# A change to a kernel

A Trainium2 kernel in Tile for eight cores. Each change is traced through the code before it is run; then its result is given, and at the end why.

## The inputs

From the reference program:

~~~python
D_MODEL = 1024
BATCH = 1
SEQ = 512
DEPTH = 1
HEAD_DIM = 64
N_MOBA_HEADS = 6
N_SB_HEADS = 6
N_MEM_HEADS = 4
MOBA_WIDTH = N_MOBA_HEADS * HEAD_DIM
SB_WIDTH = N_SB_HEADS * HEAD_DIM
MEM_WIDTH = N_MEM_HEADS * HEAD_DIM
N_MEM = 256
MOBA_BLOCK = 256
MOBA_TOPK = 3
MOBA_QCHUNK = 64
SB_QBLOCK = 128
N_BUCKETS = 32
MAX_DISTANCE = 128
N_GROUPS = 4
EXPERTS_PER_GROUP = 8
N_EXPERTS = N_GROUPS * EXPERTS_PER_GROUP
EXPERT_TOPK = 2
D_EXPERT = 512
MOE_BLOCK = 256
N_BRANCH = 3
PROJ_WIDTH = 3 * MOBA_WIDTH + 3 * SB_WIDTH + MEM_WIDTH + N_BRANCH * D_MODEL
DEEPNORM_ALPHA = (2.0 * DEPTH) ** 0.25
DEEPNORM_BETA = (8.0 * DEPTH) ** -0.25
LN_EPS = 1e-5
NEG = -1e30
kernel_name = "hybrid_moba_stickbreak_memxattn_hiermoe_deepnorm"
_drawn_inputs = setup_float32
def setup_float32(seed: int = 0) -> dict:
    key = jax.random.key(0)
    ks = jax.random.split(key, 20)
    f32 = jnp.float32
    L, D = DEPTH, D_MODEL
    def nrm(k, shape, scale):
        return jax.random.normal(k, shape, f32) * scale
    return {
        "x": nrm(ks[0], (BATCH, SEQ, D), 1.0),
        "mem": nrm(ks[1], (BATCH, N_MEM, D), 1.0),
        "w_in": nrm(ks[2], (L, D, PROJ_WIDTH), D ** -0.5),
        "w_mem_kv": nrm(ks[3], (L, D, 2 * MEM_WIDTH), D ** -0.5),
        "rel_bias": nrm(ks[4], (N_BUCKETS, N_MOBA_HEADS), 0.5),
        "w_br_moba": nrm(ks[5], (L, MOBA_WIDTH, D), MOBA_WIDTH ** -0.5),
        "w_br_sb": nrm(ks[6], (L, SB_WIDTH, D), SB_WIDTH ** -0.5),
        "w_br_mem": nrm(ks[7], (L, MEM_WIDTH, D), MEM_WIDTH ** -0.5),
        "w_out": nrm(ks[8], (L, D, D), D ** -0.5 * DEEPNORM_BETA),
        "ln1_g": 1.0 + nrm(ks[9], (L, D), 0.02),
        "ln1_b": nrm(ks[10], (L, D), 0.02),
        "w_router_group": nrm(ks[11], (L, D, N_GROUPS), D ** -0.5),
        "b_router_group": nrm(ks[12], (L, N_GROUPS), 0.01),
        "w_router_expert": nrm(ks[13], (L, D, N_EXPERTS), D ** -0.5),
        "b_router_expert": nrm(ks[14], (L, N_EXPERTS), 0.01),
        "w_gate": nrm(ks[15], (L, N_EXPERTS, D, D_EXPERT), D ** -0.5),
        "w_up": nrm(ks[16], (L, N_EXPERTS, D, D_EXPERT), D ** -0.5),
        "w_down": nrm(ks[17], (L, N_EXPERTS, D_EXPERT, D), D_EXPERT ** -0.5 * DEEPNORM_BETA),
        "ln2_g": 1.0 + nrm(ks[18], (L, D), 0.02),
        "ln2_b": nrm(ks[19], (L, D), 0.02),
    }
def setup_float32(seed=0):
    import zlib
    import numpy as np
    out = dict(_drawn_inputs(seed))
    spreads = {}
    factors = {'b_router_group': 7.592, 'b_router_expert': 7.561, 'ln2_g': 2.913, 'ln2_b': 2.842}
    for name, (base, spread) in spreads.items():
        noise = np.random.default_rng([zlib.crc32(name.encode()), seed]).standard_normal(out[name].shape)
        drawn = base * np.exp(spread * noise) if base else spread * noise
        out[name] = __import__('jax').numpy.asarray(drawn.astype(out[name].dtype))
    for name, factor in factors.items():
        out[name] = (out[name] * factor).astype(out[name].dtype)
    return out
def setup_inputs():
    return {k: jnp.asarray(v).astype(jnp.bfloat16) for k, v in setup_float32(0).items()}
~~~

## The kernel

This version passes the check below. Parts that the changes do not touch are left out, as marked.

~~~python
import math
from contextlib import ExitStack
import numpy as np
import ml_dtypes
from concourse import mybir
import concourse.bass as bass
from concourse.libnrt import PhysicalAddress, get_dma_mask_from_physical, logical_to_physical_core_id
ds = bass.ds
BF = mybir.dt.bfloat16
F32 = mybir.dt.float32
U32 = mybir.dt.uint32
ALU = mybir.AluOpType
ACT = mybir.ActivationFunctionType
AX = mybir.AxisListType
ALPHA = 2.0 ** 0.25
EPS = 1e-5
NEG = -1e30
C = 64
GROUPS = [list(range(8))]
def input_shard_spec():
    ax = ("core_a", "core_b", "hbm")
    return {
        "w_gate": (None, ax, None, None),
        "w_up": (None, ax, None, None),
        "w_down": (None, ax, None, None),
    }
def _bucket(rel):
    rel = np.maximum(rel, 0)
    relf = np.maximum(rel, 1).astype(np.float32)
    large = 16 + (np.log(relf / np.float32(16)) / np.float32(math.log(8.0)) * np.float32(16)).astype(np.int32)
    return np.where(rel < 16, rel, np.minimum(large, 31))
def _onehot():
    m = np.arange(384)
    rel = m - 127
    oh = np.zeros((33, 384))
    oh[_bucket(rel), m] = (rel >= 0).astype(np.float32)
    oh[31, :] -= 1.0
    oh[32, :] = rel < 0
    return oh.astype(ml_dtypes.bfloat16)
def kernel(tc, ins, outs):
    nc = tc.nc
    oh_d = nc.inline_tensor(_onehot(), name="const_oh")
    with tc.sbuf_pool(name="wt", bufs=1) as wp, tc.psum_pool(name="ps", bufs=7) as pp, \
# ... lines 44 to 46 left out
        sp = es.enter_context(tc.sbuf_pool(name="early", bufs=1))
        def ps(name):
            return pp.tile([128, 512], F32, name=name, tag="ps")
        def psb(name):
            return pp.tile([128, 1024], BF, name=name, tag="ps")
        def after(ins, earlier):
            tc.add_manual_dep(ins.ins, earlier.ins.name,
                              mybir.DependencyInfo(mybir.DependencyClass.NoSync, mybir.DependencyReason.DATA), reason="order")
        def table(name, earlier):
            after(nc.scalar.preload_act_table_set(name), earlier)
        pid = nc.sync.partition_id()
# ... lines 58 to 62 left out
        dum = wp.tile([128, 512], BF, name="dum")
        nc.vector.memset(dum[:], 0.0)
        wps = wpp.tile([128, 512], F32, name="wps")
        def keep_busy(n, w=512, after=None):
            for _ in range(n):
                m = tc.keep_in_program_order(nc.tensor.matmul(wps[:, 0:w], dum[:, 0:128], dum[:, 0:w], start=True, stop=True))
                if after is not None:
                    tc.add_manual_dep(m.ins, after.ins.name,
                                      mybir.DependencyInfo(mybir.DependencyClass.Sync, mybir.DependencyReason.DATA), reason="paced")
                    after = None
        keep_busy(6)
        ca = wp.tile([128, 4, 128], BF, name="ca")
        cg = wp.tile([128, 2, 128], BF, name="cg")
        nc.gpsimd.memset(cg[:, 0, :], 1.0)
        IDN, ANT, NT, NEGM = (ca[:, i, :] for i in range(4))
        ONE, NO = cg[:, 0, :], cg[:, 1, :]
        cb = wp.tile([128, 224], BF, name="cb")
        US = cb[:, 0:128]
        IOT = cb[:, 128:192]
        IO32 = cb[0:64, 128:160]
        COLG = cb[0:64, 192:224]
        selh = wp.tile([2, 128], BF, name="selh")
        SELH = selh[:]
        def select(out, src, step, base, cm, op, fill=0.0):
            nc.gpsimd.affine_select(out=out, in_=src, pattern=[[step, 128]], compare_op=op, fill=fill, base=base, channel_multiplier=cm)
# ... lines 88 to 90 left out
        x = sp.tile([128, 4, 1024], BF, name="x", tag="x")
# ... lines 92 to 94 left out
        W = sp.tile([128, 8, 3, 2, 64], BF, name="W")
        WM = sp.tile([128, 8, 4, 64], BF, name="WM")
        rb = wp.tile([33, 1], BF, name="rb")
        nc.vector.memset(rb[32:33, :], NEG)
        oh = wp.tile([33, 384], BF, name="oh")
        BAND = wp.tile([128, 240], BF, name="band")
        PAIR = wp.tile([128, 128], F32, name="pair")
        IDF = wp.tile([128, 128], F32, name="idf")
        lnr = wp.tile([2, 4, 512], BF, name="lnr")
        WRe = wp.tile([128, 2, 4, 32], BF, name="WRe")
        WRg = wp.tile([128, 2, 4, 4], BF, name="WRg")
        gb = wp.tile([128, 2, 2, 4], BF, name="gb")
        BRb = wp.tile([1, 40], BF, name="BRb")
        nc.gpsimd.memset(BRb[:], NEG)
        EPSC = wp.tile([128, 1], F32, name="epsc")[:]
# ... lines 110 to 118 left out
        def few(n):
            for _ in range(min(n, len(small))):
                o, i = small.pop(0)
                nc.sync.dma_start(out=o, in_=i)
        def head_w(t, b):
            o = b * 1152 + t * 384
            nc.sync.dma_start(out=W[:, :, t, b, :],
                              in_=win[:, ds(hab * 64 + o, 64)].rearrange("(k p) c -> p k c", p=128))
# ... lines 127 to 134 left out
        mem = sp.tile([128, 2, 1024], BF, name="mem")
# ... lines 136 to 145 left out
        WG = sp.tile([128, 8, 384], BF, name="WG")
# ... lines 147 to 149 left out
        WBR = sp.tile([128, 8, 512], BF, name="WBR")
        wchain = []
        wq = []
        def wdma(out, in_):
            wq.append((out, in_))
        def release(n, after=None):
            for _ in range(min(n, len(wq))):
# ... lines 157 to 159 left out
                if after is not None:
                    tc.add_manual_dep(d.ins, after.ins.name, dep, reason="weight stream stage")
                    after = None
                if wchain:
                    tc.add_manual_dep(d.ins, wchain[-1].ins.name,
                                      mybir.DependencyInfo(mybir.DependencyClass.NoSync, mybir.DependencyReason.DATA),
                                      reason="weight stream order")
                if len(wchain) >= 4:
                    tc.add_manual_dep(d.ins, wchain[-4].ins.name, dep, reason="weight stream depth")
# ... lines 169 to 173 left out
        WO = sp.tile([128, 4, 1024], BF, name="WO")
        for q in range(4):
            wdma(WO[:, q, :], ins["w_out"][0, ds(hp + q * 128, 128), :])
        EW = []
        def load_expert(pool, e):
            g = pool.tile([128, 8, 512], BF, name=f"wg{e}")
            u = pool.tile([128, 8, 512], BF, name=f"wu{e}")
            d = pool.tile([128, 4, 1024], BF, name=f"wd{e}")
# ... lines 182 to 212 left out
        xT = sp.tile([128, 8, 512], BF, name="xT")
# ... lines 214 to 220 left out
        xo = sp.tile([128, 8, 4, 16], BF, name="xo")
# ... lines 222 to 228 left out
        nc.gpsimd.iota(IOT, pattern=[[1, 64]], base=0, channel_multiplier=0, allow_small_or_imprecise_dtypes=True)
        nc.gpsimd.iota(COLG, pattern=[[1, 4], [0, 8]], base=0, channel_multiplier=0, allow_small_or_imprecise_dtypes=True)
        select(SELH, ONE[0:2, :], 1, 0, -64, ALU.is_ge)
        select(SELH, SELH, -1, 63, 64, ALU.is_ge)
        nc.gpsimd.memset(BAND[:], 0.0)
        nc.gpsimd.tensor_copy(IDF[:], IDN)
        br_ps = ps("br_ps")
        nc.tensor.matmul(br_ps[0:1, 0:384], rb[:], oh[:], start=True, stop=True)
        brow = sp.tile([1, 384], BF, name="brow")
        nc.vector.tensor_copy(brow[:], br_ps[0:1, 0:384])
        H = sp.tile([128, 256], BF, name="H")
        bv = brow[:, 0:256]
        nc.scalar.dma_start(out=H[:], in_=bass.AP(bv.tensor, bv.offset, [list(bv.ap[0]), [1, 128], [1, 256]]))
        qT = sp.tile([128, 512], BF, name="qT")
        kTa = sp.tile([128, 512], BF, name="kTa")
        kTb = sp.tile([128, 512], BF, name="kTb")
        V = sp.tile([128, 4, 2, 64], BF, name="V")
        Vm = sp.tile([128, 2, 64], BF, name="Vm")
        qm = sp.tile([128, 512], BF, name="qm")
        km = sp.tile([128, 256], BF, name="km")
        nc.gpsimd.memset(kTa[64:128, :], 0.0)
        nc.gpsimd.memset(kTb[0:64, :], 0.0)
        p = ps("q")
        for k in range(8):
            nc.tensor.matmul(p[:], W[:, k, 0].rearrange("p a c -> p (a c)"), xT[:, k, :], start=(k == 0), stop=(k == 7))
        nc.vector.tensor_scalar(qT[:], p[:], 0.125, None, op0=ALU.mult)
        p = ps("k")
        for k in range(8):
# ... lines 257 to 260 left out
        def vproj(j):
            for k in range(8):
                nc.tensor.matmul(pv[:, j * 128:(j + 1) * 128], xT[:, k, j * 128:(j + 1) * 128],
                                 W[:, k, 2].rearrange("p a c -> p (a c)"), start=(k == 0), stop=(k == 7))
        vproj(0)
        zps = {}
        SPm = sp.tile([128, 4, 512], BF, name="SPm")
        AP = sp.tile([128, 2, 4, 512], BF, name="AP", tag="x")
        AT, Pa = AP[:, 0], AP[:, 1]
        for kc in (3, 2, 1, 0):
            w = 512 - 128 * kc
            z = ps(f"z{kc}")
            nc.tensor.matmul(z[:, 0:w], kTb[:, kc * 128:(kc + 1) * 128], qT[:, kc * 128:512], start=True, stop=False)
            nc.tensor.matmul(z[:, 0:128], IDN, NEGM, start=False, stop=True)
            sp_last = nc.scalar.activation(SPm[:, kc, 0:w], z[:, 0:w], ACT.Softplus)
            zps[kc] = z
        table("exp_and_others", sp_last)
        for j in range(1, 4):
            vproj(j)
        nc.vector.tensor_copy(V[:], pv[:].rearrange("p (j a c) -> p j a c", j=4, a=2))
        def gate(b):
            p = ps("g")
            for k in range(8):
                nc.tensor.matmul(p[:], WG[:, k, b * 128:(b + 1) * 128], xT[:, k, :], start=(k == 0), stop=(k == 7))
            last = nc.scalar.activation(GT[:, b, :, :].rearrange("p s (j t) -> p j s t", j=4),
                                        p[:].rearrange("p (j s t) -> p j s t", j=4, s=8), ACT.Tanh, scale=0.5)
            return last
        GT = sp.tile([128, 3, 8, 64], BF, name="GT")
        mx = sp.tile([128, 4], F32, name="mx")
        nmx = sp.tile([128, 4], F32, name="nmx")
        rs = sp.tile([128, 4], F32, name="rs")
        def moba_scores(qc):
            w = 128 * (qc + 1)
            s = ps("s")
            nc.tensor.matmul(s[:, 0:w], qT[:, qc * 128:(qc + 1) * 128], kTa[:, 0:w], start=True, stop=False)
            k0 = max(0, qc - 1)
            for kc in range(k0, qc + 1):
                nc.tensor.matmul(s[:, kc * 128:(kc + 1) * 128], H[:, (qc - kc) * 128:(qc - kc + 1) * 128], ANT,
                                 start=False, stop=(kc == qc))
            nc.vector.reduce_max(mx[:, qc:qc + 1], s[:, 0:w], axis=AX.X)
            nc.vector.tensor_scalar(nmx[:, qc:qc + 1], mx[:, qc:qc + 1], -1.0, None, op0=ALU.mult)
            nc.scalar.activation(Pa[:, qc, 0:w], s[:, 0:w], ACT.Exp, bias=nmx[:, qc:qc + 1], accum_out=rs[:, qc:qc + 1])
        def sb_sum(kc):
            w = 512 - 128 * kc
            z = zps[kc]
            for k2 in range(3, kc, -1):
                nc.tensor.matmul(z[:, (k2 - kc) * 128:w], NO, SPm[:, k2, 0:512 - 128 * k2], start=False, stop=False, skip_group_check=True)
            nc.tensor.matmul(z[:, 0:w], NT, SPm[:, kc, 0:w], start=False, stop=True, skip_group_check=True)
            nc.scalar.activation(AT[:, kc, 0:w], z[:, 0:w], ACT.Exp)
        moba_scores(3)
# ... lines 311 to 317 left out
        mT = sp.tile([128, 8, 256], BF, name="mT")
        for j in range(2):
# ... lines 320 to 323 left out
            nc.vector.tensor_copy(mT[:, :, j * 128:(j + 1) * 128], tv)
        nc.gpsimd.tensor_copy(WM[:, :, 2, :], WM[:, :, 1, :])
        p = ps("qm_ps")
        for k in range(4):
            for g in range(2):
                nc.tensor.matmul(p[g * 64:(g + 1) * 64, :], WM[:, g * 4 + k, 0, :], xT[:, g * 4 + k, :],
                                 start=(k == 0), stop=(k == 3))
        nc.vector.tensor_scalar(qm[:], p[:], 0.125, None, op0=ALU.mult)
        p = ps("km_ps")
        for k in range(8):
# ... lines 334 to 341 left out
        Yn = sp.tile([128, 4, 192], BF, name="Yn")
# ... lines 343 to 348 left out
        mm = sp.tile([128, 4], F32, name="mm")
        nmm = sp.tile([128, 4], F32, name="nmm")
        ms = sp.tile([128, 4], F32, name="ms")
        Pm = sp.tile([128, 4, 256], BF, name="Pm")
        for h2 in range(2):
            s = ps("sm")
            for q2 in range(2):
                qc = h2 * 2 + q2
                nc.tensor.matmul(s[:, q2 * 256:(q2 + 1) * 256], qm[:, qc * 128:(qc + 1) * 128], km[:], start=True, stop=True)
            nc.vector.reduce_max(mm[:, h2 * 2:h2 * 2 + 2], s[:].rearrange("p (a b) -> p a b", a=2), axis=AX.X)
            nc.vector.tensor_scalar(nmm[:, h2 * 2:h2 * 2 + 2], mm[:, h2 * 2:h2 * 2 + 2], -1.0, None, op0=ALU.mult)
            for q2 in range(2):
                qc = h2 * 2 + q2
                nc.scalar.activation(Pm[:, qc, :], s[:, q2 * 256:(q2 + 1) * 256], ACT.Exp, bias=nmm[:, qc:qc + 1],
                                     accum_out=ms[:, qc:qc + 1])
        PTa = sp.tile([128, 4, 512], BF, name="PTa")
        ya = ps("ya")
# ... lines 366 to 383 left out
        ra = sp.tile([128, 4], F32, name="ra")
        nc.vector.reciprocal(ra[:], rs[:])
        nc.vector.tensor_tensor(Yn[:, :, 0:64], ya[:, 0:256].rearrange("p (j c) -> p j c", j=4),
                                ra[:].unsqueeze(2).to_broadcast([128, 4, 64]), op=ALU.mult)
        PTm = sp.tile([128, 4, 2, 128], BF, name="PTm")
        t = psb("ptm")
# ... lines 390 to 399 left out
        rm = sp.tile([128, 4], F32, name="rm")
        nc.vector.reciprocal(rm[:], ms[:])
        ymi = nc.vector.tensor_tensor(Yn[:, :, 128:192], ym[:, 0:256].rearrange("p (j c) -> p j c", j=4),
                                rm[:].unsqueeze(2).to_broadcast([128, 4, 64]), op=ALU.mult)
        release(2, ymi)
        last_tanh = gate(2)
        Gr = sp.tile([128, 3, 4, 128], BF, name="Gr")
        Yr = sp.tile([128, 3, 8, 64], BF, name="Yr")
        PMs = sp.tile([128, 2, 256], F32, name="PMs")
        PR = sp.tile([128, 2, 256], F32, name="PR")
        def cores(arm):
            base = arm.logical - arm.logical % 8
            return arm.logical % 8, [logical_to_physical_core_id(base + q, arm.node_id_4) for q in range(8)]
        def masks(phys, q):
            m = [get_dma_mask_from_physical(phys[q], d) for d in phys]
            far = min(m, key=lambda v: bin(v).count("1"))
            return [v if v == far else v & ~far or v for v in m]
        def send(cc, arm, phys, sem, pieces, whole=False):
            q = arm.logical % 8
            m = [get_dma_mask_from_physical(phys[q], d) for d in phys] if whole else masks(phys, q)
            groups = {}
            for S, a, b in pieces:
                dst = PhysicalAddress.from_phys(phys[S], node_id=arm.node_id_4)
                groups.setdefault(m[S], []).append(([a], [bass.Dst(b, rid=dst.rid, pnc=dst.pnc, write_sem=sem.sem)]))
            cc.remote_dma_fused([bass.RemoteDMATransfer(dma_engine_mask=k, pieces=v) for k, v in groups.items()])
        def lanes(phys, q, r):
            return bin(masks(phys, q)[r]).count("1")
        mixcc = es_mix.enter_context(tc.collective(replica_groups=GROUPS, shared_outs=[Gr[:], Yr[:], PR[:]], sems=5))
        for arm in tc.SwitchCoreId([mybir.EngineType.Pool], n=128):
            r, phys = cores(arm)
            def send_y(t3, sem):
                send(mixcc, arm, phys, sem, [(S, Yn[T * 16:T * 16 + 16, j, t3 * 64:t3 * 64 + 64],
                                              Yr[w * 64 + j * 16:w * 64 + j * 16 + 16, t3, r, :])
                                             for S in range(8) for w, T in ((0, S ^ 1), (1, S)) for j in range(4)])
            def send_g(b):
                g = 3 * r + b
                send(mixcc, arm, phys, mixcc.sems[2], [(S, GT[:, b, T, :], Gr[:, g // 8, g % 4, w * 64:w * 64 + 64])
                                                       for S in range(g % 8 // 4, 8, 2) for w, T in ((0, S ^ 1), (1, S))])
# ... lines 438 to 446 left out
            mixcc.wait_inc(mixcc.sems[2], sum(lanes(phys, g // 3, r) for g in range(24) if g % 8 // 4 == r % 2), acquire=[Gr[:]])
        pace = tc.keep_in_program_order(nc.tensor.matmul(wps[:], dum[:, 0:128], dum[:], start=True, stop=True))
        release(7, pace)
        table("natural_log_exp_and_others", last_tanh)
        LN = wp.tile([128, 4, 512], BF, name="LN")
        def ln_rows(i, later=None):
            p = ps("lnp")
            nc.tensor.matmul(p[:], SELH, lnr[:, i, :], start=True, stop=True)
            c = nc.scalar.copy(LN[:, i, :], p[:])
            if later is not None:
                after(c, later)
        yT = sp.tile([128, 8, 128], BF, name="yT")
# ... lines 459 to 464 left out
        for i in range(2):
            nc.vector.tensor_scalar(yT[:, 4 * i:4 * i + 4], tp[i][:, 0:512].rearrange("p (i t) -> p i t", i=4), 0.5 / ALPHA, None,
                                    op0=ALU.mult)
        brp = []
        for i0, i1 in ((0, 3), (3, 6), (6, 8)):
# ... lines 470 to 476 left out
        WRb = sp.tile([128, 8, 40], BF, name="WRb")
        nc.gpsimd.memset(WRb[:], 0.0)
        nc.gpsimd.tensor_copy(WRb[:, :, 0:4], WRg[:].rearrange("p h k c -> p (h k) c"))
        nc.gpsimd.tensor_copy(WRb[:, :, 8:40], WRe[:].rearrange("p h k c -> p (h k) c"))
        WRx = wp.tile([128, 8, 40], F32, name="WRx")
        gcb = sp.tile([128, 2, 8, 64], BF, name="gcb")
        gbv = gb[:].rearrange("p i h k -> p i (h k)")
        nc.gpsimd.tensor_tensor(WRx[:], WRb[:], gbv[:, 0].unsqueeze(2).to_broadcast([128, 8, 40]), op=ALU.mult)
        for i in range(2):
            nc.gpsimd.tensor_copy(gcb[:, i], gbv[:, i].unsqueeze(2).to_broadcast([128, 8, 64]))
        p = ps("s12")
        nc.tensor.matmul(p[0:64, 40:80], ONE[0:1, 0:64], BRb[:], start=True, stop=False)
        for k in range(8):
            nc.tensor.matmul(p[0:64, 40:80], gcb[:, 1, k, :], WRb[:, k, :], start=False, stop=(k == 7))
        for k in range(8):
            nc.tensor.matmul(p[0:64, 0:40], gcb[:, 0, k, :], WRb[:, k, :], start=(k == 0), stop=(k == 7))
        S12 = wp.tile([64, 80], F32, name="S12")
        nc.scalar.copy(S12[:], p[0:64, 0:80])
        mg = sp.tile([128, 2, 4, 64], BF, name="mg")
        tb = sp.tile([128, 3, 2, 4, 64], BF, name="tb")
        Gv = Gr[:].rearrange("p b c (w t) -> p b w c t", w=2)
        def gated(b, w):
            tc.keep_in_program_order(nc.vector.scalar_tensor_tensor(
                tb[:, b, w], Gv[:, b, w], 1.0, brp[b][:, w], op0=ALU.add, op1=ALU.mult))
        def gsum(o, i0, i1):
            tc.keep_in_program_order(nc.vector.tensor_tensor(o, i0, i1, op=ALU.add))
        for w in range(2):
            gated(0, w)
# ... lines 505 to 508 left out
        def half_mix(w, mix, first):
            for c in range(4):
                for q in range(2):
                    for h in range(2):
                        o = h * 512 + q * 256
                        nc.tensor.matmul(mix[q][h * 64:(h + 1) * 64, 0:256], mg[:, w, c, :], WO[:, c, o:o + 256],
                                         start=(first and c == 0), stop=(c == 3), skip_group_check=True)
        mix = [ps("mix0"), ps("mix1")]
        for q in range(2):
            for h in range(2):
                for i in range(2):
                    nc.tensor.matmul(mix[q][h * 64:(h + 1) * 64, i * 128:i * 128 + 128],
                                     xo[:, h * 4 + q * 2 + i].rearrange("p j t -> p (j t)"), IDN, start=(i == 0), stop=False,
                                     skip_group_check=True)
        pm = [ps("pm0"), ps("pm1")]
        half_mix(0, pm, True)
        for q in range(2):
            pmi = nc.scalar.copy(PMs[:, q], pm[q][:, 0:256])
            if q == 0:
                pm0 = pmi
        ln_rows(0, pmi)
        ln_rows(1, pmi)
        half_mix(1, mix, False)
        for arm in tc.SwitchCoreId([mybir.EngineType.Pool], n=128):
            r, phys = cores(arm)
            for q in range(2):
                send(mixcc, arm, phys, mixcc.sems[3 + q], [(r ^ 1, PMs[:, q], PR[:, q])], whole=True)
            for q in range(2):
                mixcc.wait_inc(mixcc.sems[3 + q], bin(get_dma_mask_from_physical(phys[r ^ 1], phys[r])).count("1"), acquire=[PR[:, q]])
        es_mix.close()
        release(7, pm0)
        bsum = wp.tile([128, 16], F32, name="bsum")
        nc.vector.reduce_sum(bsum[:], IDF[:].rearrange("p (b c) -> p c b", b=8), axis=AX.X)
        nc.vector.tensor_copy(BAND[:, 112:128], bsum[:])
        nc.gpsimd.tensor_tensor(PAIR[:, 0:64], IDF[:, 0:64], IDF[:, 64:128], op=ALU.add)
        nc.gpsimd.tensor_scalar(PAIR[:, 64:128], PAIR[:, 0:64], 1.0 / 1024, None, op0=ALU.mult)
        nc.gpsimd.tensor_copy(PAIR[:, 0:64], PAIR[:, 64:128])
        IDR = wp.tile([128, 128], BF, name="idr")
        for h in range(2):
            c = slice(h * 64, h * 64 + 64)
            nc.gpsimd.tensor_copy(IDR[:, c].rearrange("p (a b t) -> p a b t", a=2, b=2),
                                  IDN[:, c].rearrange("p (b a t) -> p a b t", a=2, b=2))
        def ln_finish(sps):
            mo = wp.tile([128, 4], F32, name="mo", bufs=2)
            nc.vector.tensor_scalar(mo[:, 2:3], sps[:, 0:1], sps[:, 0:1], sps[:, 1:2], op0=ALU.mult, op1=ALU.subtract)
            tc.keep_in_program_order(nc.scalar.activation(mo[:, 2:3], mo[:, 2:3], ACT.Ln, scale=-1.0, bias=EPSC))
            nc.scalar.activation(mo[:, 3:4], mo[:, 2:3], ACT.Exp, scale=-0.5)
            return mo, sps[:, 0:1]
        mxs = wp.tile([128, 2, 256], F32, name="mxs")
        def ln_pair(m4):
            sps = ps("sps")
            for c in range(2):
                tc.keep_in_program_order(nc.tensor.matmul(sps[:, 0:2], PAIR[:], m4[:, c, :], start=(c == 0), stop=(c == 1)))
            return sps
        m4 = wp.tile([128, 2, 2], F32, name="m4", bufs=2)
        sq = wp.tile([128, 2, 256], F32, name="sq")
        mxf = mxs[:].rearrange("p q d -> p (q d)")
        for q in range(2):
            nc.vector.tensor_tensor_reduce(mxs[:, q], mix[q][:, 0:256], PR[:, q], 1.0, 0.0, op0=ALU.add, op1=ALU.add, accum_out=m4[:, q, 0:1])
            nc.scalar.activation(sq[:, q], mxs[:, q], ACT.Square, accum_out=m4[:, q, 1:2])
        rp = [ps("rp0"), ps("rp1")]
        for k in range(4):
            tc.keep_in_program_order(nc.tensor.transpose(rp[k // 2][:, (k % 2) * 128:(k % 2 + 1) * 128], mxf[:, k:512:4], IDF[:]))
        sps = ln_pair(m4)
        es.close()
        es = ExitStack()
        sp = es.enter_context(tc.sbuf_pool(name="late", bufs=1, reuse_waits="tile"))
        load_expert(sp, 3)
        rT = sp.tile([128, 4, 128], F32, name="rT")
# ... lines 578 to 584 left out
        x1b = sp.tile([128, 512], BF, name="x1b")
        x1l = sp.tile([128, 512], BF, name="x1l")
        mo, mean = ln_finish(sps)
        xr = sp.tile([128, 512], F32, name="xr")
        x1 = sp.tile([128, 512], F32, name="x1")
        L = sp.tile([64, 40], F32, name="L")
        ed0 = sp.tile([64, 1], F32, name="nr")[:]
        g8 = sp.tile([64, 8], F32, name="g8")
        gi8 = sp.tile([64, 8], U32, name="gi8")
        inorder = tc.keep_in_program_order
        inorder(nc.vector.scalar_tensor_tensor(xr[:], mxf, mean, LN[:, 0, :], op0=ALU.subtract, op1=ALU.mult))
        inorder(nc.vector.tensor_scalar(ed0, mo[0:64, 3:4], -1.0, None, op0=ALU.mult))
        inorder(nc.vector.scalar_tensor_tensor(x1b[:], xr[:], mo[:, 3:4], LN[:, 1, :], op0=ALU.mult, op1=ALU.add))
        inorder(nc.vector.scalar_tensor_tensor(L[:], S12[:, 0:40], mean[0:64], lg[0:64, 0:40], op0=ALU.mult, op1=ALU.subtract))
        inorder(nc.vector.scalar_tensor_tensor(L[:], L[:], ed0, S12[:, 40:80], op0=ALU.mult, op1=ALU.add))
        ev = inorder(nc.vector.max(g8[:], L[:, 0:8]))
        keep_busy(3, after=ev)
        inorder(nc.vector.max_index(gi8[:], g8[:], L[:, 0:8]))
        gf = sp.tile([64, 1], F32, name="gf")
        inorder(nc.vector.tensor_copy(gf[:], gi8[:, 0:1]))
        gd = sp.tile([64, 4], F32, name="gd")
        ge = sp.tile([64, 4], F32, name="ge")
        gs = sp.tile([64, 1], F32, name="gs")
        Lm = sp.tile([64, 32], F32, name="Lm")
        inorder(nc.vector.tensor_scalar(Lm[:], COLG, gf[:], NEG, op0=ALU.not_equal, op1=ALU.mult))
        inorder(nc.vector.tensor_scalar(gd[:], L[:, 0:4], g8[:, 0:1], None, op0=ALU.subtract))
        nc.scalar.activation(ge[:], gd[:], ACT.Exp, accum_out=gs[:])
        inorder(nc.vector.tensor_tensor(Lm[:], Lm[:], L[:, 8:40], op=ALU.add))
        e8 = sp.tile([64, 8], F32, name="e8")
        ei8 = sp.tile([64, 8], U32, name="ei8")
        ev = nc.vector.max(e8[:], Lm[:])
        keep_busy(4, after=ev)
        nc.vector.max_index(ei8[:], e8[:], Lm[:])
        ef = sp.tile([64, 2], F32, name="ef")
        ed = sp.tile([64, 4], F32, name="ed")
        nc.vector.tensor_tensor(ed[:, 0:1], e8[:, 1:2], e8[:, 0:1], op=ALU.subtract)
        last_exp = nc.scalar.activation(ed[:, 1:2], ed[:, 0:1], ACT.Exp)
        H1 = sp.tile([64, 32], F32, name="H1")
        H2 = sp.tile([64, 32], F32, name="H2")
        nc.vector.tensor_copy(ef[:], ei8[:, 0:2])
        nc.vector.tensor_scalar(H1[:], IO32, ef[:, 0:1], None, op0=ALU.is_equal)
        nc.vector.tensor_scalar(H2[:], IO32, ef[:, 1:2], None, op0=ALU.is_equal)
        h2i = nc.vector.scalar_tensor_tensor(ed[:, 2:3], ed[:, 1:2], 1.0, gs[:], op0=ALU.add, op1=ALU.mult)
        nc.vector.reciprocal(ed[:, 3:4], ed[:, 2:3])
        nc.vector.scalar_tensor_tensor(H2[:], H2[:], ed[:, 1:2], H1[:], op0=ALU.mult, op1=ALU.add)
        Gd = sp.tile([64, 32], F32, name="Gd")
        gdi = nc.vector.tensor_scalar(Gd[:], H2[:], ed[:, 3:4], None, op0=ALU.mult)
        release(100, h2i)
        ln_rows(2, last_exp)
        ln_rows(3, last_exp)
        keep_busy(2, after=gdi)
        G4 = sp.tile([128, 4, 4], F32, name="G4")
        Mk = sp.tile([128, 5, 4], BF, name="Mk")
        nc.gpsimd.memset(Mk[:, 4], 0.0)
        thr = sp.tile([1, 512 // C - 1], F32, name="thr")
        for i in range(512 // C - 1):
            nc.gpsimd.memset(thr[:, i:i + 1], float(C * (i + 1)))
        X1r = sp.tile([128, 4, 2, 512], BF, name="X1r")
        with tc.collective(replica_groups=GROUPS, shared_outs=[G4[:], X1r[:]], sems=2) as cc:
# ... lines 644 to 652 left out
            cc.wait_inc(sem, 64, acquire=[X1r[:]])
        table("silu_and_others", last_exp)
        nc.vector.tensor_scalar(Mk[:, 0:4], G4[:], 0.0, None, op0=ALU.is_gt)
        ps0 = sp.tile([128, 4, 4], F32, name="ps0")
        nc.vector.tensor_scalar(ps0[:], Mk[:, 0:4], -1e6, 1e6, op0=ALU.mult, op1=ALU.add)
        pos = ps("pos")
        nc.tensor.matmul(pos[:, 0:20], US, Mk[:].rearrange("p j e -> p (j e)"), start=True, stop=False, skip_group_check=True)
        for j in range(4):
            nc.tensor.matmul(pos[:, (j + 1) * 4:20], ONE, Mk[:, j, :].unsqueeze(1).to_broadcast([128, 4 - j, 4]),
                             start=False, stop=(j == 3), skip_group_check=True)
        keep_busy(2)
        keep_busy(1, 256)
        ps4 = sp.tile([128, 4, 4], F32, name="ps4")
        nc.vector.tensor_tensor(ps4[:], ps0[:], pos[:, 0:16].rearrange("p (j e) -> p j e", j=4), op=ALU.add)
        G4b = sp.tile([128, 4, 4], BF, name="G4b")
        nc.vector.tensor_copy(G4b[:], G4[:])
        P = sp.tile([128, 4, 4, C], BF, name="P")
        for e in range(4):
            lastP = nc.vector.tensor_tensor(P[:, :, e, :], IOT.unsqueeze(1).to_broadcast([128, 4, C]),
                                    ps4[:, :, e].unsqueeze(2).to_broadcast([128, 4, C]), op=ALU.is_equal)
        x1i = nc.vector.scalar_tensor_tensor(x1[:], xr[:], mo[:, 3:4], LN[:, 1, :], op0=ALU.mult, op1=ALU.add)
        nc.gpsimd.tensor_tensor(x1l[:], x1[:], x1b[:], op=ALU.subtract)
        tc.add_manual_dep(x1i.ins, lastP.ins.name, mybir.DependencyInfo(mybir.DependencyClass.NoSync, mybir.DependencyReason.DATA),
                          reason="after dispatch")
        cm = sp.tile([1, 1], F32, name="cm")
        nc.vector.reduce_max(cm[:], pos[0:1, 16:20], axis=AX.X)
        past = sp.tile([1, 512 // C - 1], F32, name="past")
        nc.vector.tensor_scalar(past[:], thr[:], cm[:], None, op0=ALU.is_lt)
        nrf = sp.tile([1, 1], F32, name="nrf")
        nc.vector.reduce_sum(nrf[:], past[:], axis=AX.X)
        nri = sp.tile([1, 1], mybir.dt.int32, name="nri")
        nc.vector.tensor_copy(nri[:], nrf[:])
        XG = sp.tile([128, 2, 8, 128], BF, name="XG")
        PT = sp.tile([128, 3, 4, 128], BF, name="PT")
        gsl = sp.tile([128, 3], F32, name="gsl")
        Ys = sp.tile([128, 2, 1024], BF, name="Ys")
        def dispatch(P):
            for pr in range(2):
# ... lines 691 to 706 left out
                for e in range(2):
                    for i in range(2) if pr else [e]:
                        nc.vector.tensor_scalar(gsl[i * 64:i * 64 + 64, pr + e * pr:pr + e * pr + 1], gp[e * 64:e * 64 + 64, e:e + 1],
                                                1.0 / ALPHA, None, op0=ALU.mult)
                for j in range(4):
                    nc.tensor.transpose(t[:, j * 128:(j + 1) * 128], P[:, j, 2 * pr:2 * pr + 2, :].rearrange("p e c -> p (e c)"), IDN)
                nc.vector.tensor_copy(PT[:, pr], t[:, 0:512].rearrange("p (j t) -> p j t", j=4))
                if pr:
                    for i in range(2):
                        nc.gpsimd.tensor_copy(PT[64 - i * 64:128 - i * 64, 2], PT[i * 64:i * 64 + 64, 1])
        dispatch(P)
        Part = sp.tile([128, 4, 1024], BF, name="Part")
        Rr = sp.tile([128, 4, 1024], BF, name="Rr")
        def gate_up(e, extra=None, pw=None):
            pw = pw or [ps("pg"), ps("pu")]
            paced = e == 3 and extra is None
            for w in range(2):
                p = pw[w]
                for i in range(32):
                    k, f = (i // 4, i % 4) if paced else (i % 8, i // 8)
                    nc.tensor.matmul(p[:, f * 64:f * 64 + 64], EW[e][w][:, k, f * 128:(f + 1) * 128],
                                     XG[:, e // 2, k, (e % 2) * 64:(e % 2) * 64 + 64],
                                     start=(i == 0 if paced else k == 0), stop=(k == 7), skip_group_check=True)
            sg = sp.tile([128, 256], F32, name="sg", bufs=2)
            a = nc.scalar.activation(sg[:], pw[0][:, 0:256], ACT.Silu)
            hh = sp.tile([128, 4, 64], BF, name="hh" if extra is None else "hhx", bufs=4)
            nc.vector.tensor_tensor(hh[:].rearrange("p f c -> p (f c)"), sg[:], pw[1][:, 0:256], op=ALU.mult)
            return hh, a
        pinned = [False]
        def pin(f):
            return (lambda *a, **k: tc.keep_in_program_order(f(*a, **k))) if pinned[0] else f
        def down(pr, hh, py, h):
            for f in range(4):
                for i in range(2):
                    nc.tensor.matmul(py[i * 64:i * 64 + 64, :], hh[i][:, f, :], EW[2 * pr + i][2][:, f, h * 512:(h + 1) * 512],
                                     start=(f == 0), stop=(f == 3), skip_group_check=True)
        def down2(hh, py, h):
            v = EW[2][2][:, :, h * 512:(h + 1) * 512].rearrange("p f (q a c) -> p f q a c", q=2, a=2)
            for f in range(4):
                for i in range(2):
                    nc.tensor.matmul(py[i * 64:i * 64 + 64, 0:256], hh[:, f, :], v[:, f, :, 1 - i, :],
                                     start=(f == 0), stop=(f == 3), skip_group_check=True)
            o = Ys[:, 1, h * 512:(h + 1) * 512].rearrange("p (q a c) -> p q a c", q=2, a=2)
            pv = py[:, 0:256].rearrange("p (q c) -> p q c", q=2)
            nc.scalar.activation(o[0:64, :, 1, :], pv[0:64], ACT.Copy, scale=gsl[0:64, 1:2])
            nc.vector.tensor_scalar(o[64:128, :, 0, :], pv[64:128], gsl[64:128, 1:2], None, op0=ALU.mult)
        def down3(hh, pys, q):
            t = slice(q * 128, q * 128 + 128)
            for f in range(4):
                for i in range(2):
                    pin(nc.tensor.matmul)(pys[i if q == 3 else q % 2][i * 64:i * 64 + 64, t], hh[:, f, :],
                                          EW[3][2][:, f, q * 256 + i * 128:q * 256 + i * 128 + 128],
                                          start=(f == 0), stop=(f == 3), skip_group_check=True)
            o = q * 256
            for i in range(2):
# ... lines 762 to 764 left out
                if b == 0:
                    nc.scalar.activation(d, pys[0][r, t], ACT.Copy, scale=gsl[r, 2:3])
                else:
                    nc.vector.tensor_scalar(d, pys[1][r, t], gsl[r, 2:3], None, op0=ALU.mult)
        def scale(pr, py, h):
            o = h * 512
            if pr:
                for i in range(2):
                    r = slice(i * 64, i * 64 + 64)
                    nc.scalar.activation(Ys[r, 1, o:o + 512], py[r, :], ACT.Copy, scale=gsl[r, 1 + i:2 + i])
            else:
                nc.scalar.activation(Ys[:, 0, o:o + 512], py[:], ACT.Copy, scale=gsl[:, 0:1])
        def back(pr, j, h, p):
            pin(nc.tensor.matmul)(p[:], PT[:, pr, j, :], Ys[:, pr, h * 512:(h + 1) * 512], start=(pr == 0), stop=(pr == 1),
                             skip_group_check=True)
        def overflow(nr):
            PartX = sp.tile([128, 4, 1024], BF, name="PartX")
            nc.gpsimd.memset(PartX[:], 0.0)
            psr = sp.tile([128, 4, 4], F32, name="psr")
            nc.vector.tensor_copy(psr[:], ps4[:])
            PX = sp.tile([128, 4, 4, C], BF, name="PX")
            with tc.For_i(0, nr):
                nc.vector.tensor_scalar(psr[:], psr[:], -float(C), None, op0=ALU.add)
                for e in range(4):
                    nc.vector.tensor_tensor(PX[:, :, e, :], IOT.unsqueeze(1).to_broadcast([128, 4, C]),
                                            psr[:, :, e].unsqueeze(2).to_broadcast([128, 4, C]), op=ALU.is_equal)
                dispatch(PX)
                for pr in range(2):
                    hx = [gate_up(2 * pr + i, True)[0] for i in range(2)]
                    for h in range(2):
                        py = ps("py")
                        down(pr, hx, py, h)
                        scale(pr, py, h)
                for j in range(4):
                    for h in range(2):
# ... lines 800 to 802 left out
                        o = PartX[:, j, h * 512:(h + 1) * 512]
                        nc.vector.tensor_tensor(o, a[:], o, op=ALU.add)
            return PartX
        def first(again=None):
            hh = [gate_up(e, again)[0] for e in range(3)]
            for h in range(2):
                py = ps("py")
                down(0, hh, py, h)
                scale(0, py, h)
            for h in range(2):
                down2(hh[2], ps("py"), h)
        first()
        y2 = sp.tile([128, 2, 256], BF, name="y2")
        warm = sp.tile([128, 2, 8], BF, name="warm")
        def combine(cc, PartX):
            cc.remote_dma_broadcast_einops(warm[:, 0, :], dum[:, 0:8], remote_sem=cc.sems[4], rearrange="R p S -> S p R")
            cc.wait_inc(cc.sems[4], 16, acquire=[warm[:, 0, :]])
            pys = [ps("py0"), wps]
            pw = [ps("pg"), ps("pu")]
            acc = [[ps("acc") for j in range(4)]]
            for j in range(4):
                back(0, j, 0, acc[0][j])
            X0 = sp.tile([128, 2, 512], F32, name="X0", bufs=2)
            for j in range(2):
                back(0, 2 * j + 1, 1, pys[j])
                if PartX is not None:
                    nc.vector.tensor_tensor(X0[:, j], pys[j][:], PartX[:, 2 * j + 1, 512:1024], op=ALU.add)
                elif j:
                    nc.vector.tensor_copy(X0[:, j], pys[j][:])
                else:
                    nc.scalar.copy(X0[:, j], pys[j][:])
            h3, last_silu = gate_up(3, pw=pw)
            table("natural_log_exp_and_others", last_silu)
            a1 = [ps("acc") for j in range(4)]
            acc.append([a1[1], a1[0], a1[2], a1[3]])
            pinned[0] = True
            back(0, 0, 1, acc[1][0])
            def evac(q, j):
                a = acc[q // 2][j][:, q % 2 * 256:q % 2 * 256 + 256]
                c = slice(q * 256, q * 256 + 256)
                if q >= 2 and j % 2:
                    nc.vector.tensor_tensor(Part[:, j, c], a, X0[:, j // 2, q % 2 * 256:q % 2 * 256 + 256], op=ALU.add)
                elif PartX is not None:
                    nc.vector.tensor_tensor(Part[:, j, c], a, PartX[:, j, c], op=ALU.add)
                elif q < 2 and j % 2:
                    nc.vector.tensor_copy(Part[:, j, c], a)
                else:
                    nc.scalar.copy(Part[:, j, c], a)
            esem = [cc.sems[i] for i in (0, 1, 2, 3, 10)]
            def gather(q):
                h, c = q // 2, slice(q % 2 * 256, q % 2 * 256 + 256)
                for j in range(4):
                    for i in range(2):
                        n = q % 2 * 256 + i * 128
                        pin(nc.tensor.matmul)(acc[h][j][:, n:n + 128], PT[:, 2 - i, j, :],
                                              Ys[:, 1, h * 512 + n:h * 512 + n + 128],
                                              start=(q >= 2 and j % 2 == 1), stop=True, skip_group_check=True)
                    evac(q, j)
                    if j % 2:
                        o = slice(q * 256, q * 256 + 256)
                        cc.remote_dma_broadcast_einops(Rr[:, j - 1:j + 1, o], Part[:, j - 1:j + 1, o],
                                                       remote_sem=esem[4 if q == 3 and j == 3 else q],
                                                       rearrange="R (S p) j d -> S (R p) j d")
            down3(h3, pys, 0)
            back(0, 2, 1, acc[1][2])
            down3(h3, pys, 1)
            gather(0)
            down3(h3, pys, 2)
            gather(1)
            down3(h3, pys, 3)
            gather(2)
            gather(3)
            zf = [ps("zf0"), ps("zf1")]
            for c in range(2):
                cs = slice(c * 256, c * 256 + 256)
                for i, xx in enumerate((x1b, x1l)):
                    for r in range(0, 128, 32):
                        pin(nc.tensor.matmul)(zf[c][r:r + 32, 0:256], IDR[:, r:r + 32], xx[:, cs], start=(i == 0), stop=False,
                                              skip_group_check=True, tile_position=(0, r))
            pinned[0] = False
            for q in range(4):
                o = slice(q * 256, q * 256 + 256)
                if q < 3:
                    cc.wait_inc(esem[q], 32, acquire=[Rr[:, :, o]])
                else:
                    cc.wait_inc(esem[3], 16, acquire=[Rr[:, 0:2, o]])
                    cc.wait_inc(esem[4], 16, acquire=[Rr[:, 2:4, o]])
            for h in range(2):
                for c in range(2):
                    for j in range(4):
                        o, r = 112 - j // 2 * 16, h * 64 + j % 2 * 32
                        nc.tensor.matmul(zf[c][r:r + 32, 0:256], BAND[:, o:o + 32], Rr[:, j, h * 512 + c * 256:h * 512 + c * 256 + 256],
                                         start=False, stop=(j >= 2), skip_group_check=True, tile_position=(0, r))
            m4 = wp.tile([128, 2, 2], F32, name="m4", bufs=2)
            zs = sp.tile([128, 2, 256], F32, name="zs")
            nc.scalar.activation(zs[:, 0], zf[0][:, 0:256], ACT.Copy, accum_out=m4[:, 0, 0:1])
            nc.vector.tensor_scalar(zs[:, 1], zf[1][:, 0:256], 1.0, 0.0, op0=ALU.mult, op1=ALU.add, accum_out=m4[:, 1, 0:1])
            nc.scalar.activation(sq[:, 0], zf[0][:, 0:256], ACT.Square, accum_out=m4[:, 0, 1:2])
            nc.vector.tensor_tensor_reduce(sq[:, 1], zs[:, 1], zs[:, 1], 1.0, 0.0, op0=ALU.mult, op1=ALU.add, accum_out=m4[:, 1, 1:2])
            sps = ln_pair(m4)
            mo2, mean2 = ln_finish(sps)
            xr2 = sp.tile([128, 2, 256], F32, name="xr2")
            for c in range(2):
                tc.keep_in_program_order(nc.vector.scalar_tensor_tensor(
                    xr2[:, c], zf[c][:, 0:256], mean2, LN[:, 2, c * 256:c * 256 + 256], op0=ALU.subtract, op1=ALU.mult))
                tc.keep_in_program_order(nc.vector.scalar_tensor_tensor(
                    y2[:, c], xr2[:, c], mo2[:, 3:4], LN[:, 3, c * 256:c * 256 + 256], op0=ALU.mult, op1=ALU.add))
        nr = nc.values_load(nri[0:1, 0:1], engines=mybir.ALL_ENGINES, min_val=0, max_val=512 // C - 1)
        Ft = sp.tile([128, 2, 2, 4, 256], BF, name="F")
        nc.gpsimd.memset(Ft[:], 0.0)
        F = Ft[:]
        with tc.collective(replica_groups=GROUPS, shared_outs=[Rr[:], warm[:], F], sems=11) as cc:
            with tc.If(nr > 0, preferred_fallthrough_block=False) as cmp:
                PartX = overflow(nr)
                dispatch(P)
                first(True)
                combine(cc, PartX)
            with cmp.Else():
                combine(cc, None)
            fsem = [cc.sems[i] for i in (5, 6, 8, 9)]
            cc.remote_dma_broadcast_einops(warm[:, 1, :], dum[:, 0:8], remote_sem=cc.sems[7], rearrange="R p S -> S p R")
            cc.wait_inc(cc.sems[7], 16, acquire=[warm[:, 1, :]])
            for arm in tc.SwitchCoreId([mybir.EngineType.Pool], n=128):
                r = arm.logical % 8
                base = arm.logical - r
                dst = PhysicalAddress.from_phys(logical_to_physical_core_id(base, arm.node_id_4), node_id=arm.node_id_4)
                mask = get_dma_mask_from_physical(arm.pa.phys, dst.phys)
                for c in range(2):
                    for h in range(2):
                        cc.remote_dma_fused([bass.RemoteDMATransfer(
                            dma_engine_mask=mask,
# ... lines 934 to 952 left out
~~~

## The check

Each version is built for the chip and then run in the instruction-level simulator with its race detector on. The run must end, and the outputs must be finite and agree with the reference within bounds. A version can fail by a data race, a semaphore race, a deadlock, NaN or inf, wrong values, a read of memory that it has not written, or a refusal by the build. The simulator fills memory that was never written with NaN and refuses most reads of bytes that still belong to an earlier tile. Tile gives a tile its slot at its first write; tiles of one tag take their slots in the order in which the code first writes them, while other ready work may be reordered; a deadlock over slots is found when the kernel is built. The race detector takes semaphore waits and drains, with what follows from them, as order. Queue order serves between TensorE's matmuls and transposes, except in the row-tile case below; on another engine it does not order a compute instruction's write after an earlier compute instruction's read, whatever the distance. It also counts as data races, when nothing orders them, two engines on one PSUM bank and 32-partition quadrant, reads included; two matmuls from different row tiles of one tiling mode into one bank and quadrant; and two Pool instructions in which different Q7 cores both read or both write the same 16 partitions, the cores being counted from each operand's start partition. A wait on an engine's compute instruction covers its earlier compute instructions. Most reads of SBUF or PSUM bytes last written under another tensor's name are refused, padding included.

## Change 1, to the kernel above

~~~diff
--- before.py
+++ after.py
@@ -543,6 +543,10 @@
         nc.gpsimd.tensor_tensor(PAIR[:, 0:64], IDF[:, 0:64], IDF[:, 64:128], op=ALU.add)
         nc.gpsimd.tensor_scalar(PAIR[:, 64:128], PAIR[:, 0:64], 1.0 / 1024, None, op0=ALU.mult)
         nc.gpsimd.tensor_copy(PAIR[:, 0:64], PAIR[:, 64:128])
+        SC = wp.tile([128, 3, 128], F32, name="pairs")
+        for i, f in enumerate((-1.0, 128.0, -128.0)):
+            nc.gpsimd.tensor_scalar(SC[:, i], PAIR[:], f, None, op0=ALU.mult)
+        NPAIR, P128, N128 = SC[:, 0], SC[:, 1], SC[:, 2]
         IDR = wp.tile([128, 128], BF, name="idr")
         for h in range(2):
             c = slice(h * 64, h * 64 + 64)
@@ -832,7 +836,6 @@
                 else:
                     nc.scalar.copy(X0[:, j], pys[j][:])
             h3, last_silu = gate_up(3, pw=pw)
-            table("natural_log_exp_and_others", last_silu)
             a1 = [ps("acc") for j in range(4)]
             acc.append([a1[1], a1[0], a1[2], a1[3]])
             pinned[0] = True
@@ -894,13 +897,24 @@
                         nc.tensor.matmul(zf[c][r:r + 32, 0:256], BAND[:, o:o + 32], Rr[:, j, h * 512 + c * 256:h * 512 + c * 256 + 256],
                                          start=False, stop=(j >= 2), skip_group_check=True, tile_position=(0, r))
             m4 = wp.tile([128, 2, 2], F32, name="m4", bufs=2)
-            zs = sp.tile([128, 2, 256], F32, name="zs")
-            nc.scalar.activation(zs[:, 0], zf[0][:, 0:256], ACT.Copy, accum_out=m4[:, 0, 0:1])
-            nc.vector.tensor_scalar(zs[:, 1], zf[1][:, 0:256], 1.0, 0.0, op0=ALU.mult, op1=ALU.add, accum_out=m4[:, 1, 0:1])
+            zs = sp.tile([128, 256], F32, name="zs")
+            nc.scalar.activation(zs[:], zf[0][:, 0:256], ACT.Copy, accum_out=m4[:, 0, 0:1])
             nc.scalar.activation(sq[:, 0], zf[0][:, 0:256], ACT.Square, accum_out=m4[:, 0, 1:2])
-            nc.vector.tensor_tensor_reduce(sq[:, 1], zs[:, 1], zs[:, 1], 1.0, 0.0, op0=ALU.mult, op1=ALU.add, accum_out=m4[:, 1, 1:2])
-            sps = ln_pair(m4)
-            mo2, mean2 = ln_finish(sps)
+            bn = sp.tile([128, 2, 3], F32, name="bn")
+            msq = sp.tile([128, 2], F32, name="msq")
+            nc.vector.bn_stats(bn[:].rearrange("p a b -> p (a b)"), zf[1][:, 0:256])
+            nc.vector.tensor_tensor(msq[:], bn[:, :, 1], bn[:, :, 1], op=ALU.mult)
+            sps = ps("sps")
+            terms = [(0, PAIR[:], m4[:, 0, 0:1]), (1, PAIR[:], m4[:, 0, 1:2]), (2, NPAIR, m4[:, 0, 0:1])]
+            terms += [(o, m, bn[:, i, 1:2]) for i in range(2) for o, m in ((0, P128), (2, N128))]
+            terms += [(1, PAIR[:], bn[:, i, 2:3]) for i in range(2)]
+            terms += [(1, P128, msq[:, i:i + 1]) for i in range(2)]
+            for i, (o, m, v) in enumerate(terms):
+                inorder(nc.tensor.matmul(sps[:, o:o + 1], m, v, start=(i == 0), stop=(i == len(terms) - 1), skip_group_check=True))
+            mo2 = wp.tile([128, 4], F32, name="mo", bufs=2)
+            mean2 = sps[:, 0:1]
+            inorder(nc.vector.tensor_scalar(mo2[:, 2:3], sps[:, 0:1], sps[:, 2:3], sps[:, 1:2], op0=ALU.mult, op1=ALU.add))
+            nc.gpsimd.tensor_scalar(mo2[:, 3:4], mo2[:, 2:3], EPS / ALPHA ** 2, -0.5, op0=ALU.add, op1=ALU.pow)
             xr2 = sp.tile([128, 2, 256], F32, name="xr2")
             for c in range(2):
                 tc.keep_in_program_order(nc.vector.scalar_tensor_tensor(
~~~

### Trace

1. The diff, hunk by hunk.
   - Hunk 1 adds `SC` in `wp`, [128,3,128] F32, 1536 bytes per partition, filled by three Pool `tensor_scalar` from `PAIR`.
   - Hunk 2 drops `table("natural_log_exp_and_others", last_silu)` in `combine`.
   - Hunk 3 shrinks `zs` to [128,256] and adds `bn` [128,2,3] and `msq` [128,2]. It replaces `ln_pair` with eleven-or-fewer one-column matmuls into `sps` columns 0 to 2, and Ln/Exp with a Pool `pow` into `mo2[:, 3:4]`.

2. `PAIR` contents. `PAIR[:, 0:64]` becomes IDF left plus IDF right, so the entry is 1 where p mod 64 equals the column. `PAIR[:, 64:128]` is that over 1024, and the last copy puts it back in 0:64. `SC[:, 0]` is then -1/1024, `SC[:, 1]` is 1/8 and `SC[:, 2]` is -1/8 at the pair entries. The reads of `PAIR[:]` cover both halves, each written before. All Pool operands start at partition 0, so core k meets its own partitions 16k to 16k+15 every time. The cross-core staleness that the Trainium skill (GPSIMD Engine Reference) describes needs partitions of a different core.

3. Does every term have the right weight? The list is:
   - i=0 (col 0, PAIR, sum of half 0);
   - i=1 (col 1, PAIR, squares of half 0);
   - i=2 (col 2, NPAIR, sum of half 0);
   - i=3..6 (col 0 P128 and col 2 N128, for the even and odd mean);
   - i=7,8 (col 1, PAIR, `bn[:, i, 2:3]`);
   - i=9,10 (col 1, P128, `msq`).

   That makes eleven. `bn_stats` over 256 values gives two triples, taken here as count, mean and count times variance of 128 values each. Sum of half 1 = 128(me+mo), over 1024 = 1/8 each, which is what P128 holds. Squares of half 1 = M2e + M2o + 128(me²+mo²), weights 1/1024 and 1/8, which match. The triple's layout is not stated by the Trainium skill. Were the third entry a plain variance, column 1 would be too small, so this stays a residual risk. The code treats it consistently as count times variance.

4. PSUM flags. `start=(i == 0)` falls only on column 0. The skill's PSUM page says such a matmul clears the bits of the whole 2 KiB bank on the written quadrants, here all four, since each lhsT has 128 columns. Term 1 then finds column 1 clear and overwrites. Term 2 does the same in column 2. Terms 3 to 10 accumulate on set bits. `inorder` holds them in sequence, so no column is added to before term 0 clears. Only term 10 (column 1) carries `stop`. Columns 0 and 2 are read without one, and last_mm acts as flag 0, while `skip_group_check=True` is set. The passing `z` tiles are likewise read over columns past 128 whose only matmul had `stop=False`. No stale column results.

5. Variance. `tensor_scalar(mo2[:, 2:3], sps[:, 0:1], sps[:, 2:3], sps[:, 1:2], mult, add)` gives mean·(-mean) + E[x²], positive. One tensor input comes from PSUM and two pointer scalars, both F32; the removed code had the same count of each. Then (var + EPS/ALPHA²)^-0.5. Is that the old epsilon? `EPSC` is filled in left-out lines. By algebra, z is (αx1 + moe)/α, because `gsl` carries 1/ALPHA and x1 enters unscaled, so the right epsilon is EPS/α². The exponent and both immediates are fine for fp32.

6. Could `pow` on Pool be refused? Its operands are `mo2` in SBUF, not PSUM, so the rule against Pool touching PSUM is kept; that rule also explains why the preceding subtraction is on Vector. Whether Pool carries `pow` is not stated by the skill. Nothing printed rules it out.

7. Reads of bytes never written. `m4[:, 0, 0:1]` and `m4[:, 0, 1:2]` come from the two ACT `accum_out`. `m4[:, 1]` and `sq[:, 1]` are no longer written here, and no term reads them. `bn` is written whole as [128,6]; `msq` reads `bn[:, :, 1]`, two values at step 3. `mean2 = sps[:, 0:1]` is written before the xr2 reads. `mo2[:, 3:4]` is written by Pool and read by the y2 instruction. `zs` is only written.

8. Bank sharing. `bn_stats` reads zf[1] on Vector; ACT reads zf[0] only. Later `scalar_tensor_tensor` on Vector reads zf[0] after ACT's two reads. Vector reaches it only behind `sps`, which depends on `m4` from both ACT instructions. `sps` is read by Vector alone, after term 10 through its column 1. One bank is requested at the same place in the `ps` order as before, so slot order is unchanged.

9. Tile slots. `mo` and `m4` keep their tag and `bufs=2`. The first norm's `mo` is last read by `x1i`, before the If. The two branches each write `bn`, `msq`, `zs`, as happened with the former `zs`. Does a Pool instruction in this place form a cycle? Pool's arrival waits for `Rr` come earlier and do not depend on `mo2`. The `sems[7]` wait lies after the If, whose instructions are scheduled as a unit. `pow` needs only Vector's result, which needs PE. That chain runs one way.

10. Removed table load. It was an ACT preload ordered behind `last_silu`. Remaining ACT work in `combine` is Copy and Square, and Ln and Exp have gone. Cheap fillers sit in every set; should Square need a load, the build places it before the activation. No semaphore wait of another engine hung on the preload.

11. Space. `wp` grows by 1536 bytes, `sp` falls by 1024 and gains about 64 with padding: net near 576 in the late phase. Printed late tiles come to about 109 KB, `wp` about 21 KB, three earlier experts 73,728 bytes: near 204,000 of about 212,800 before growth. The early phase is some 8 KB lower. The total is not exact, but growth is small.

12. `inorder` is bound in the enclosing function before `combine` is called. The ordering chain on Vector, variance then xr2 then y2, agrees with the data flow, since y2 alone needs Pool's result. `msq` has two SBUF inputs in one quadrant, so the Vector hang condition is not met.

13. Weighing. No certain fault was met. The riskiest new access is the read of `sps` columns 1 and 2 built without their own start; it is closed by `start=(i == 0)` clearing the bank under `inorder`. Residual doubt lies in the meaning of the `bn_stats` triple and in `pow` on Pool. The forecast is that the version passes.

Verdict before the run: it passes the check (chance of passing: 83 in 100).

### Result

The version was refused by the build.

~~~text
AssertionError: tensor_scalar on nc.gpsimd: op0=add and op1=pow must each be one of bypass, add, subtract, mult, max, min, is_equal, is_gt, is_ge, is_le, is_lt, the Pool engine's TENSOR_SCALAR op set (neuron-cc: NCC_IXCG966 "Instruction engine check failed (Pool)"; a bit-vector op pair is a Vector-engine-only form there, NCC_IBIR766). not_equal and the bit-vector ops run on nc.vector.tensor_scalar; divide, pow, mod and abs_max on neither engine's tensor_scalar
~~~

## Trying a fix

The message refuses a Pool tensor_scalar with op0=add and op1=pow. The change's line filling `mo2[:, 3:4]` from `mo2[:, 2:3]` is the only printed one with that pair; step 6 raised the question but left it open. The assertion says that pow is on neither engine's tensor_scalar, so moving the line to Vector cannot help. The other printed Pool tensor_scalar calls, `SC` included, use mult, which is listed. A repair must supply (variance + epsilon)^-0.5 by another route. The first norm's route through `ACT.Ln` and `ACT.Exp` passes already. Here Vector forms mean times minus mean plus E[z²], so the variance is positive and Ln needs no scale of -1. `EPSC` likely holds EPS/ALPHA², as the former second norm used it. These functions need their table again, so the dropped preload returns; the statistics of the change stay.

~~~diff
--- before.py
+++ after.py
@@ -837,4 +837,5 @@
                     nc.scalar.copy(X0[:, j], pys[j][:])
             h3, last_silu = gate_up(3, pw=pw)
+            table("natural_log_exp_and_others", last_silu)
             a1 = [ps("acc") for j in range(4)]
             acc.append([a1[1], a1[0], a1[2], a1[3]])
@@ -915,5 +916,6 @@
             mean2 = sps[:, 0:1]
             inorder(nc.vector.tensor_scalar(mo2[:, 2:3], sps[:, 0:1], sps[:, 2:3], sps[:, 1:2], op0=ALU.mult, op1=ALU.add))
-            nc.gpsimd.tensor_scalar(mo2[:, 3:4], mo2[:, 2:3], EPS / ALPHA ** 2, -0.5, op0=ALU.add, op1=ALU.pow)
+            inorder(nc.scalar.activation(mo2[:, 2:3], mo2[:, 2:3], ACT.Ln, bias=EPSC))
+            nc.scalar.activation(mo2[:, 3:4], mo2[:, 2:3], ACT.Exp, scale=-0.5)
             xr2 = sp.tile([128, 2, 256], F32, name="xr2")
             for c in range(2):
~~~

No pow remains, and both activations have the form that `ln_finish` already uses, with the sign adapted to a positive variance. The patch adds no tile. What the refusal may have hidden is the `bn_stats` call with its triple's layout, the eleven matmuls into one bank, and the 1536 bytes of `SC` in a nearly full SBUF. The weights agree with count, mean and count times variance, so a pass is the likelier end. Chance of passing: 79 in 100.

The patched version passed the check.

The pass confirms that Ln and Exp replace the refused `pow`, and that the `bn_stats` sums and the eleven matmuls keep the values within bounds; the patched version was not run on a chip. The patch cures the fault, but gives up the Pool step and the dropped table load. The value of `EPSC` was inferred from its earlier use, since the lines that fill it are left out. No run tested the returned preload alone.

## Why change 1 failed

The rule that decides comes from the message: each of the two ops of a Pool `tensor_scalar` is tested on its own against that engine's op set, so a legal first op does not carry the second one. The message names no shape, dtype or memory as a reason. Before the change the second norm called `ln_finish`, which computes the inverse root on ScalarE, so no printed line asked Pool or Vector for a power.

On a chip. The build refuses this version, so no program exists and nothing reaches a chip.

The trace in hindsight. Step 6 went wrong. It asked the right question, whether Pool `pow` could be refused, and then ended with "Nothing printed rules it out", so absence of a rule stood in for legality. Step 13 repeated the doubt but left the forecast at a pass. Before the run, no other printed instruction used `ALU.pow`, and the removed call reached a path that makes the same inverse root from `ACT.Ln` and `ACT.Exp`. That could not prove the refusal, yet it gave the new op no support.

Step 9 also says that Pool's arrival waits for `Rr` come earlier. By default `cc.wait_inc` only declares the gain and executes nothing on Pool; later accesses to the acquired buffers do the waiting. The doubt about the `bn_stats` triple in steps 3 and 13 named no fault of this version: the patched version keeps the same weights and meets the value bounds.

To carry over. When a change moves arithmetic to a `tensor_scalar` on Pool, check `op0` and `op1` each against the op set in the message; `pow` is outside it and is refused on Vector's `tensor_scalar` too. An op that no other line of the kernel uses on that engine stays open as a build risk until a rule covers it.
